# A change to a kernel

A Trainium2 kernel in raw Bass. Each change is traced through the code before it is run; then its result is given, and at the end why.

## The inputs

From the reference program:

~~~python
D_MODEL = 1024
BATCH = 1
SEQ = 256
DEPTH = 1
HEAD_DIM = 64
DIFF_WIDTH = D_MODEL // 2
DIFF_V_DIM = 2 * HEAD_DIM
N_DIFF_HEADS = DIFF_WIDTH // DIFF_V_DIM
MOBA_WIDTH = D_MODEL - DIFF_WIDTH
N_MOBA_HEADS = MOBA_WIDTH // HEAD_DIM
MIX_WIDTH = DIFF_WIDTH + MOBA_WIDTH
DQ_COLS = N_DIFF_HEADS * 2 * HEAD_DIM
DK_COLS = N_DIFF_HEADS * 2 * HEAD_DIM
DV_COLS = N_DIFF_HEADS * DIFF_V_DIM
MQ_COLS = N_MOBA_HEADS * HEAD_DIM
MK_COLS = N_MOBA_HEADS * HEAD_DIM
MV_COLS = N_MOBA_HEADS * HEAD_DIM
IN_WIDTH = DQ_COLS + DK_COLS + DV_COLS + MQ_COLS + MK_COLS + MV_COLS
Q_BLOCK = 128
MOBA_Q_BLOCK = 64
MOBA_BLOCK = 256
MOBA_TOPK = 3
N_BUCKETS = 32
MAX_DISTANCE = 128
N_BIAS_HEADS = N_DIFF_HEADS + N_MOBA_HEADS
N_GROUPS = 4
EXPERTS_PER_GROUP = 8
N_EXPERTS = N_GROUPS * EXPERTS_PER_GROUP
EXPERT_TOPK = 2
EXPERT_FF = D_MODEL // 2
EPS = 1e-6
NEG = -1e30
kernel_name = "hymba_diff_moba_hmoe_block"
_drawn_inputs = setup_inputs
def setup_inputs(seed: int = 0) -> dict:
    key = jax.random.key(seed)
    ks = jax.random.split(key, 24)
    f32 = jnp.float32
    nrm = lambda k, shape, s: jax.random.normal(k, shape, f32) * s
    gain = lambda k, shape: 1.0 + 0.05 * jax.random.normal(k, shape, f32)
    d = D_MODEL
    return {
        "x": nrm(ks[0], (BATCH, SEQ, d), 1.0),
        "c": nrm(ks[1], (BATCH, d), 1.0),
        "w_ada": nrm(ks[2], (DEPTH, d, 6 * d), 0.5 * d ** -0.5),
        "b_ada": nrm(ks[3], (DEPTH, 6 * d), 0.01),
        "pre_mix_gain": gain(ks[4], (DEPTH, d)),
        "post_mix_gain": gain(ks[5], (DEPTH, d)),
        "pre_ffn_gain": gain(ks[6], (DEPTH, d)),
        "post_ffn_gain": gain(ks[7], (DEPTH, d)),
        "w_in": nrm(ks[8], (DEPTH, d, IN_WIDTH), d ** -0.5),
        "lambda_q1": nrm(ks[9], (DEPTH, HEAD_DIM), 0.1),
        "lambda_k1": nrm(ks[10], (DEPTH, HEAD_DIM), 0.1),
        "lambda_q2": nrm(ks[11], (DEPTH, HEAD_DIM), 0.1),
        "lambda_k2": nrm(ks[12], (DEPTH, HEAD_DIM), 0.1),
        "diff_head_gain": gain(ks[13], (DEPTH, DIFF_V_DIM)),
        "w_out": nrm(ks[14], (DEPTH, MIX_WIDTH, d), MIX_WIDTH ** -0.5),
        "rel_bias": nrm(ks[15], (N_BUCKETS, N_BIAS_HEADS), 0.5),
        "w_group": nrm(ks[16], (DEPTH, d, N_GROUPS), d ** -0.5),
        "b_group": nrm(ks[17], (DEPTH, N_GROUPS), 0.01),
        "w_expert": nrm(ks[18], (DEPTH, d, N_EXPERTS), d ** -0.5),
        "b_expert": nrm(ks[19], (DEPTH, N_EXPERTS), 0.01),
        "w_gate": nrm(ks[20], (DEPTH, N_EXPERTS, d, EXPERT_FF), d ** -0.5),
        "w_up": nrm(ks[21], (DEPTH, N_EXPERTS, d, EXPERT_FF), d ** -0.5),
        "w_down": nrm(ks[22], (DEPTH, N_EXPERTS, EXPERT_FF, d), EXPERT_FF ** -0.5),
    }
def setup_inputs(seed=0):
    import zlib
    import numpy as np
    out = dict(_drawn_inputs(seed))
    spreads = {}
    factors = {'post_ffn_gain': 4.15,
     'lambda_q1': 8.0,
     'lambda_k1': 2.767,
     'b_group': 3.262,
     'b_expert': 2.959}
    for name, (base, spread) in spreads.items():
        noise = np.random.default_rng([zlib.crc32(name.encode()), seed]).standard_normal(out[name].shape)
        drawn = base * np.exp(spread * noise) if base else spread * noise
        out[name] = jnp.asarray(drawn.astype(out[name].dtype))
    for name, factor in factors.items():
        out[name] = (out[name] * factor).astype(out[name].dtype)
    return out
~~~

## The kernel

This version passes the check below. Parts that the changes do not touch are left out, as marked.

~~~python
import math
from contextlib import ExitStack
import concourse.bass as bass
from concourse import mybir
P = 128
SEQ, D = 256, 1024
TT = SEQ // P
DC = D // P
HEAD = 64
N_DIFF, N_MOBA = 4, 8
N_BIAS = N_DIFF + N_MOBA
PAIRS = N_DIFF + N_MOBA // 2
N_BUCKETS, MAX_DISTANCE = 32, 128
N_GROUPS, PER_GROUP = 4, 8
N_EXPERTS = N_GROUPS * PER_GROUP
FF = D // 2
# ... lines 17 to 19 left out
UW = 2048
RING = 12
AHEAD = 2
IN_FLIGHT = 3
HALF = 512
UPE = 6
UPT = 2 * UPE
SLOTS = 64
PASSES = SEQ // SLOTS
TURNS = N_EXPERTS // 2
LAST_TWO = TURNS // 2 - 1
ONEHOTS = 2 * TT + 1
HALVED = (3, 5)
# ... lines 33 to 39 stand in the diff
    units = halves[0] + halves[1]
    ada2 = [("ada", a, k) for a in (1, 2) for k in range(DC)]
    between = (3, 2, 3, 8)
    for b in range(2, 6):
# ... lines 44 to 47 left out
UNITS = prologue_units()
BASE = len(UNITS)
UNIT_AT = {u: n for n, u in enumerate(UNITS)}
ADA_ORDER = [u for u in UNITS if u[0] == "ada"]
def slot_of(n):
    return n % RING
def uses_of(n):
    return n // RING + 1
# ... lines 56 to 69 left out
def build(nc, x, c, w_ada, b_ada, pre_mix_gain, post_mix_gain, pre_ffn_gain, post_ffn_gain, w_in,
          lambda_q1, lambda_k1, lambda_q2, lambda_k2, diff_head_gain, w_out, rel_bias,
          w_group, b_group, w_expert, b_expert, w_gate, w_up, w_down, out):
    f32, f32r, bf16, i32 = mybir.dt.float32, mybir.dt.float32r, mybir.dt.bfloat16, mybir.dt.int32
    ALU, ACT, AX = mybir.AluOpType, mybir.ActivationFunctionType, mybir.AxisListType
    ctx = ExitStack()
    with ctx:
        def sb(name, shape, dt=f32, at=ctx):
# ... lines 78 to 84 stand in the diff
        ident = sb("ident", [P, P])
        ones = sb("ones", [P, P])
        ident16 = sb("ident16", [P, P], bf16)
        slot_no = sb("slot_no", [P, SLOTS])
# ... lines 89 to 93 left out
        st = sb("st", [P, 64])
        epsb = sb("epsb", [P, 1])
        hgain = sb("hgain", [P, 1])
        gain2 = sb("gain2", [P, DC])
        scol2 = sb("scol2", [P, DC])
        shcol2 = sb("shcol2", [P, DC])
        wr = sb("wr", [P, DC, N_GROUPS + N_EXPERTS])
# ... lines 101 to 119 left out
        S = sb("S", [P, 2, 2, 3 * P], at=early)
        PT = sb("PT", [P, 2, 3 * P], at=early)
        tabT = sb("tabT", [N_BIAS, N_BUCKETS], at=early)
        line = sb("line", [N_BIAS, 3 * P], at=early)
        gain = sb("gain", [P, 3, D], at=early)
        before = gain[:, 0, 0:P]
        upto = gain[:, 0, P:2 * P]
        qkT = sb("qkT", [P, 16, SEQ], at=early)
        MOD = sb("MOD", [P, 6 * D], at=early)
        hT = sb("hT", [P, DC, SEQ], at=early)
        cR, gainR = PT[0:DC, 1, 0:P], PT[0:DC, 1, P:2 * P]
        scaleR, shiftR = PT[0:DC, 1, 2 * P:3 * P], PT[0:DC, 0, 2 * P:3 * P]
# ... lines 132 to 144 stand in the diff
        GU = sb("GU", [P, 2 * FF])
        YH = sb("YH", [P, D], f32r)
        YL = sb("YL", [P, D], f32r)
        gcol = sb("gcol", [P, 2])
        zeros = SG[:].rearrange("p k s -> p (k s)")[:, 0:256]
        junk = W[0][:, 0:D]
        PS = ctx.enter_context(nc.psum_tensor("PS", [P, 8, 512], f32))
# ... lines 152 to 154 left out
        unit_in = [sem(f"unit_in{s}") for s in range(RING)]
        own_in = {v: sem(f"own_in{v}") for v in TWO_HOMES}
        ada_used, first_used, win_used = sem("ada_used"), sem("first_used"), sem("win_used")
        first_in = {n: sem(f"first_in{n}") for n, unit in enumerate(UNITS) if unit[0] == "first"}
# ... lines 159 to 165 left out
        router_in, hgain_in, line_out, toe_in = (sem(n) for n in ("router_in", "hgain_in", "line_out", "toe_in"))
# ... lines 167 to 175 left out
        out_mm, x2_ready, logit_mm, dve_step = (sem(n) for n in ("out_mm", "x2_ready", "logit_mm", "dve_step"))
# ... lines 177 to 187 left out
        zero_ready, high_ready, mid_ready, h3_ready = (
            sem(n) for n in ("zero_ready", "high_ready", "mid_ready", "h3_ready"))
        rest_ready = [sem(f"rest_ready{t}") for t in range(TT)]
        mod_strips, strips_out, mod_turned, col2_ready, wrs_ready, bias_mm, bias_ready = (
            sem(n) for n in ("mod_strips", "strips_out", "mod_turned", "col2_ready", "wrs_ready", "bias_mm", "bias_ready"))
        hT_low, gain2_in = sem("hT_low"), sem("gain2_in")
# ... lines 194 to 215 left out
        def most_tokens(eng):
            eng.wait_ge(placed, 1)
            return eng.value_load(maxcnt[0:1, 0:1], min_val=0, max_val=SEQ)
        def more_passes(eng, most, one_pass, p=1):
# ... lines 220 to 226 left out
        def turns_before(i, odd, p):
            return i * 2 + (odd + TURNS * p)
        def units_before(i, odd, p, u):
            return i * (2 * UPE) + (UPE * odd + u + TURNS * UPE * p)
        def turn_in_pass(i, odd):
            return odd if isinstance(i, int) and i == 0 else 2
        def is_last(i, odd):
            return isinstance(i, int) and i == LAST_TWO and odd == 1
        def unit_of(u, which):
            return 2 * u + which
        def in_own(odd, v, p):
            return p == 0 and v in (ODD_OWN if odd else EVEN_OWN)
        def home(odd, v, p):
# ... lines 240 to 253 stand in the diff
                    eng.wait_ge(half_in[u][which], 16 * (p + 1))
                elif q == (2 if u in HALVED else 0):
                    unit_arrived(eng, LAST_TWO, 1, unit_of(u, which), p)
        def both_used(eng, units):
            eng.wait_ge(unit_used[0], units)
            eng.wait_ge(unit_used[1], units)
# ... lines 260 to 269 stand in the diff
                k = source.shape[1]
                sp.dma_start(W[slot_of(n)][:].rearrange("p (k f) -> p k f", k=k), source).then_inc(unit_in[slot_of(n)], 16)
            def wait_reader(n):
                kind, a, b = UNITS[n]
                if kind == "first":
                    sp.wait_ge(first_used, FIRST_DONE[a, b])
                    if a == 1:
                        sp.wait_ge(scale_mm, b // 2 + 1)
                elif kind == "ada":
                    sp.wait_ge(ada_used, ADA_ORDER.index(UNITS[n]) + 1)
                elif kind == "win":
                    sp.wait_ge(win_used, 2 * (a + 1))
                else:
                    sp.wait_ge(wout_used if a > 1 else out_mm, 1 if a > 1 else TT)
            for n, (kind, a, b) in enumerate(UNITS):
                if n >= RING:
                    wait_reader(n - RING)
                    sp.wait_ge(unit_in[slot_of(n - IN_FLIGHT)], 16 * uses_of(n - IN_FLIGHT))
                elif n >= AHEAD:
                    sp.wait_ge(unit_in[n - AHEAD], 16)
                if kind == "first":
                    at = a * D + b // 2 * HALF
                    rows = w_ada[0].rearrange("(k p) n -> p k n", p=P)[:, 4 * (b % 2):4 * (b % 2) + 4, at:at + HALF]
                    for pair, landed in ((0, first_in[n]), (1, unit_in[n])):
                        sp.dma_start(W[n][:, 2 * pair * HALF:2 * (pair + 1) * HALF].rearrange("p (k f) -> p k f", k=2),
                                     rows[:, 2 * pair:2 * pair + 2, :]).then_inc(landed, 16)
                elif kind == "ada":
                    load(n, w_ada[0, b * P:(b + 1) * P, a * UW:(a + 1) * UW].rearrange("p (k f) -> p k f", k=1))
                elif kind == "win":
                    load(n, w_in[0].rearrange("(h k p) n -> h p k n", h=2, p=P)[b][:, :, a * 512:(a + 1) * 512])
                else:
# ... lines 301 to 312 stand in the diff
                    sp.wait_ge(mod_turned, 1)
                elif v == ODD_OWN[1]:
                    sp.wait_ge(x2_ready, 1 + TT)
                    sp.wait_ge(mod_mm, 2)
                else:
# ... lines 318 to 325 stand in the diff
                    halves = (slice(0, D), slice(D, 2 * D)) if u in HALVED else (slice(0, 2 * D),)
                    for cols in halves:
                        for which in (0, 1):
                            v = unit_of(u, which)
                            user = TURNS * (p + 1) - 1 - (2 if p == 0 and v in TWO_HOMES else 1)
                            sp.wait_ge(unit_used[which], UPE * user + u + 1)
# ... lines 332 to 338 stand in the diff
                    ready_at_first(v, 1)
                    fetch(v, 1, 2 + v % 2)
                for turn in range(1, RUN_AHEAD + 1):
                    for v in range(UPT):
                        load_unit(turn + 1 if v in TWO_HOMES else turn, v)
                for v in range(UPT):
                    if v not in TWO_HOMES:
                        load_unit(RUN_AHEAD + 1, v)
                for turn in range(RUN_AHEAD + 2, TURNS - 1):
                    for v in range(UPT):
                        load_unit(turn, v)
                last_turn(0)
            def more_pass(p):
                first = TURNS * UPE * p
                for v in range(UPT):
                    sp.wait_ge(unit_used[v % 2], first - UPE + v // 2 + 1)
                    fetch(v, 0, v % 2, p)
                with sp.Fori(1, TURNS - 1) as i:
                    for v in range(UPT):
                        sp.wait_ge(unit_used[v % 2], i * UPE + (first + v // 2 + 1 - UPE))
# ... lines 359 to 363 left out
            for part in range(2 * TT):
                t, cols = part // 2, slice(part % 2 * 512, part % 2 * 512 + 512)
                sp.wait_ge(final_row, part + 1)
                sp.dma_start(out_v[:, t, cols], Hn[:, t, cols]).then_inc(stored, 16)
            sp.wait_ge(stored, 16 * 2 * TT)
        @block.gpsimd
        def _(pool):
            def on_all(row, n):
                return bass.AP(row.tensor, row.offset, [[0, P], [1, n]])
            nc.gpsimd.memset(ones[:], 1.0).then_inc(pool_step, 1)
# ... lines 374 to 386 left out
            nc.gpsimd.memset(MOD[:, 2 * D:], 0.0).then_inc(rest_zero, 1)
# ... lines 388 to 391 left out
            for lo, hi, b in spread:
                nc.gpsimd.tensor_scalar(line[:, P - 1 + lo:P + hi], ones[0:N_BIAS, 0:1].to_broadcast([N_BIAS, hi - lo + 1]),
                                        tabT[:, b:b + 1], None, ALU.mult).then_inc(table_set, 1)
            pool.wait_ge(table_set, len(spread))
            pool.dma_start(line_dram, line[:]).then_inc(line_out, 16)
            pool.wait_ge(line_out, 16)
            pool.wait_ge(unit_in[slot_of(UNIT_AT["win", 2, 1])], 16 * uses_of(UNIT_AT["win", 2, 1]))
            pool.dma_start(toe[:], bass.AP(line_dram.tensor, 0, [[1, P], [3 * P, N_BIAS], [1, SEQ]])).then_inc(toe_in, 16)
# ... lines 400 to 412 stand in the diff
            nc.gpsimd.tensor_copy(ident16[:], ident[:]).then_inc(consts, 1)
            nc.gpsimd.tensor_copy(upto16[:], upto).then_inc(consts, 1)
            nc.gpsimd.tensor_copy(ones16[:], ones[:]).then_inc(consts, 1)
# ... lines 416 to 420 left out
            nc.gpsimd.tensor_tensor(diag, ident[:].rearrange("p (o q) -> p o q", o=1).to_broadcast([P, n, P]),
                                    st[:, 56:56 + n].rearrange("p (n o) -> p n o", o=1).to_broadcast([P, n, P]),
                                    ALU.mult).then_inc(diag_ready, 1)
            pool.wait_ge(gain_in, 32)
            pool.wait_ge(mod_row, 1)
            nc.gpsimd.tensor_tensor(MOD[:, 2 * D:3 * D], MOD[:, 2 * D:3 * D], gain[:, 1, :], ALU.mult).then_inc(gained, 1)
            pool.wait_ge(rms_mm, 2)
# ... lines 428 to 434 stand in the diff
                nc.gpsimd.tensor_copy(cur[:, buf, :, :], PG[:, bass.ds(turn * 2, 2), 0, :]).then_inc(cur_ready, 1)
            def prepare(turn, buf, m, n):
                pool.wait_ge(cur_ready, m)
                if not isinstance(n, int) or n:
                    pool.wait_ge(onehot_ready, n * ONEHOTS)
                if not (isinstance(turn, int) and turn == TURNS - 1):
                    column(turn + 1, 1 - buf)
# ... lines 442 to 445 left out
                nc.gpsimd.tensor_copy(cur16[:, buf, :, :, :], PG[:, bass.ds(turn * 2, 2), 1:4, :]).then_inc(onehot_ready, 1)
            def one_pass(p):
                at = TURNS * p
# ... lines 449 to 453 left out
                else:
                    pool.wait_ge(pass_shift, p)
                    pool.wait_ge(prep_mm, TURNS * p)
                    pool.wait_ge(cur_ready, at)
# ... lines 458 to 471 left out
        def _(act):
            def broadcast(row, n):
                return bass.AP(row.tensor, row.offset, [[0, P], [1, n]])
            with nc.allow_non_contiguous_dma(reason="small columns"):
                act.dma_start(cR, c.rearrange("b (k p) -> (b k) p", p=P)).then_inc(c_in, 16)
                act.dma_start(gainR, pre_mix_gain.rearrange("b (k p) -> (b k) p", p=P)).then_inc(pre_gain_in, 16)
                act.dma_start(scaleR, b_ada[:, D:2 * D].rearrange("b (k p) -> (b k) p", p=P)).then_inc(ada_b_in, 16)
                act.dma_start(shiftR, b_ada[:, 0:D].rearrange("b (k p) -> (b k) p", p=P)).then_inc(ada_b_in, 16)
                for t in range(TT):
                    act.dma_start(X[:, t, :], x[0, t * P:(t + 1) * P, :]).then_inc(x_in[t], 16)
# ... lines 482 to 485 left out
                act.dma_start(MOD[0:1, 2 * D:], b_ada[:, 2 * D:]).then_inc(ada_b_rest, 16)
                act.wait_ge(gain_mm, 1)
                nc.scalar.copy(gcols[:], PS[:, 1, 0:DC]).then_inc(gcol_ready, 1)
            def root_mean(n, source, squares):
                nc.scalar.activation(squares, source, ACT.Square, accum_out=st[:, n:n + 1]).then_inc(stat_sq, 1)
                act.wait_ge(stat_sq, n + 1)
                nc.scalar.activation(st[:, n:n + 1], st[:, n:n + 1], ACT.Sqrt, bias=epsb[:], scale=1.0 / D).then_inc(stat_std, 1)
            act.wait_ge(consts, 1)
            nc.scalar.activation(st[:, 14:15], epsb[:], ACT.Sqrt).then_inc(warm, 1)
# ... lines 495 to 497 left out
            for t in range(TT):
                act.wait_ge(stat_inv, t + 1)
                nc.scalar.mul(Hn[:, t, :], X[:, t, :], st[:, 48 + t:49 + t]).then_inc(h_ready, 1)
            act.wait_ge(xT_mm, 2 * TT)
            for half in range(2):
                act.wait_ge(scale_ready, half + 1)
                act.wait_ge(shift_mm, 2 * half + 1)
                nc.scalar.copy(shcol[:, 4 * half:4 * half + 2], PS[:, 3, 0:2]).then_inc(shift_ready, 1)
# ... lines 506 to 509 left out
            def projection(half):
# ... lines 511 to 513 left out
                if b in (2, 5):
                    nc.scalar.copy(Hn[:, h, (b // 3) * 512:(b // 3) * 512 + 512], bank).then_inc(proj_ready, 1)
# ... lines 516 to 520 left out
            def exps(g):
                act.wait_ge(negmax, 2 * (g + 1))
                for m in range(2):
                    for t, cols in ((0, slice(0, P)), (1, slice(P, 3 * P))):
                        col = 16 + 8 * (g % 2) + 2 * t + m
                        nc.scalar.activation(S[:, g % 2, m, cols], S[:, g % 2, m, cols], ACT.Exp,
                                             bias=st[:, col:col + 1],
                                             accum_out=st[:, col + 4:col + 5]).then_inc(exp_ready, 1)
            def transposed(g):
# ... lines 530 to 533 left out
                nc.scalar.copy(PT[:, 0:maps, :], PS[:, 4:4 + maps, 0:3 * P]).then_inc(pt_ready, 1)
            def outputs(g):
                act.wait_ge(pv_mm, g + 1)
                y = PS[:, value_bank(g), 0:SEQ]
                nc.scalar.copy(qkT[:, output_chunk(g), :], y).then_inc(y_ready, 1)
# ... lines 539 to 551 left out
            nc.scalar.activation(st[:, 10:12], st[:, 8:10], ACT.Exp).then_inc(lam_exp, 1)
# ... lines 553 to 568 left out
            nc.scalar.copy(MOD[:, 2 * D:3 * D], PS[:, 0:2, :].rearrange("p b f -> p (b f)")).then_inc(mod_row, 1)
# ... lines 570 to 572 left out
            transposed(7)
            outputs(6)
            act.wait_ge(sq_mm, 1)
            nc.scalar.activation(st[:, 56:64], PS[:, 7, 0:N_DIFF * TT], ACT.Sqrt, bias=epsb[:],
# ... lines 577 to 583 stand in the diff
                               PS[:, 4 + g, :].rearrange("p (k t) -> p k t", k=4)).then_inc(hT_ready, 1)
            def half_square(n, source, half):
                cols = slice(half * FF, half * FF + FF)
                nc.scalar.activation(sq[:, cols], source[:, cols], ACT.Square, accum_out=st[:, 16 + n:17 + n]).then_inc(stat_sq if half else y_sq, 1)
            def half_root(n, count):
                act.wait_ge(y_sum, count)
                nc.scalar.activation(st[:, n:n + 1], st[:, n:n + 1], ACT.Sqrt, bias=epsb[:], scale=1.0 / D).then_inc(stat_std, 1)
            act.wait_ge(out_mm, 1)
            root_mean(2, OUT[:, 0, :], sq)
            act.wait_ge(x2_ready, 1)
            root_mean(3, X[:, 0, :], sq)
            act.wait_ge(out_half, 1)
# ... lines 596 to 602 stand in the diff
            x2_transposed(0)
            x2_transposed(1)
            act.wait_ge(bias_mm, 1)
            nc.scalar.copy(bias[:], PS[:, 1, 0:36]).then_inc(bias_ready, 1)
            act.wait_ge(stat_sq, 5)
            act.wait_ge(x2_ready, 2)
            half_square(2, X[:, 1, :], 0)
            act.wait_ge(x2_ready, 3)
            half_square(3, X[:, 1, :], 1)
# ... lines 612 to 620 stand in the diff
            nc.scalar.copy(GU[:], PS[:, 2:4, :].rearrange("p b f -> p (b f)")).then_inc(mod_row, 1)
            act.wait_ge(pair_sub, 1)
            nc.scalar.activation(st[:, 44:46], st[:, 44:46], ACT.Exp).then_inc(pair_exp, 1)
            nc.scalar.activation(st[:, 15:16], epsb[:], ACT.Silu).then_inc(warm, 1)
            act.wait_ge(pos_mm, 1)
            def one_pass(p):
                if p:
                    act.wait_ge(scat_mm, TURNS * p)
                def output_high(buf, units):
                    both_used(act, units)
                    nc.scalar.mul(YH[:], PS[:, 2:4, :].rearrange("p b f -> p (b f)"),
                                  gcol[:, buf:buf + 1]).then_inc(yh_ready, 1)
                def tokens(n):
                    act.wait_ge(gather_mm, n * 2 + 1)
                    for k in range(4):
                        nc.scalar.activation(XT[:, k, :], PS[:, 2, k * P:(k + 1) * P], ACT.Identity,
                                             bias=shcol2[:, k:k + 1], scale=scol2[:, k:k + 1]).then_inc(xt_act, 1)
                def gate_half(n):
                    act.wait_ge(gained, 2)
                    both_used(act, n * UPE + 2)
                    nc.scalar.copy(GU[:, 0:FF], PS[:, 0, :]).then_inc(gu_half, 1)
                def up_half(n):
                    both_used(act, n * UPE + 4)
                    nc.scalar.copy(GU[:, FF:2 * FF], PS[:, 1, :]).then_inc(gu_read, 1)
                def last_output(half, units):
# ... lines 646 to 650 left out
                    nc.scalar.mul(YH[:, half * FF:(half + 1) * FF], PS[:, 2 + half, :], gcol[:, 1:2]).then_inc(yh_ready if half else yh_half, 1)
# ... lines 652 to 654 left out
                def slots(n, buf, used, bank=0):
# ... lines 656 to 658 left out
                    nc.scalar.copy(ST[:, buf, :], PS[:, bank, :].bitcast(bf16)[:, 0:SEQ]).then_inc(scatT_ready, 1)
                    for which in (0, 1):
                        rows = slice(which * SLOTS, (which + 1) * SLOTS)
                        nc.scalar.copy(gcol[rows, buf:buf + 1], PS[rows, bank, SEQ + which:SEQ + which + 1]).then_inc(scatT_ready, 1)
                def two(i):
                    for odd in (0, 1):
                        n = turns_before(i, odd, p)
                        turn = turn_in_pass(i, odd)
# ... lines 667 to 680 left out
                nc.scalar.activation(st[:, 14:15], epsb[:], ACT.Sqrt).then_inc(warm, 1)
# ... lines 682 to 688 left out
            act.wait_ge(scat_mm, TURNS)
# ... lines 690 to 693 left out
        def _(dve):
# ... lines 695 to 699 left out
            def ada(n):
                _, a, k = ADA_ORDER[n]
                at = UNIT_AT[ADA_ORDER[n]]
# ... lines 703 to 709 left out
            def first(part, k, half, begin=0, end=HALF):
                at = UNIT_AT["first", part, 2 * half + k // 4]
# ... lines 712 to 725 left out
            for half in range(2):
# ... lines 727 to 738 left out
                nc.vector.scalar_tensor_tensor(scol[:, four], PS[:, 2, 0:4], 1.0, gcols[:, four], ALU.add, ALU.mult).then_inc(scale_ready, 1)
# ... lines 740 to 746 left out
                for k in (4 * half + 2, 4 * half + 3):
                    nc.vector.tensor_scalar(hT[:, k, :], PS[:, 4 + k // 2, (k % 2) * SEQ:(k % 2 + 1) * SEQ],
                                            scol[:, k:k + 1], shcol[:, k:k + 1], ALU.mult, ALU.add).then_inc(hT_dve, 1)
# ... lines 750 to 754 left out
            nc.vector.tensor_reduce(st[:, 8:10], lams[:, 0:2, :], AX.X, ALU.add).then_inc(lam_sum, 1)
# ... lines 756 to 762 left out
            def scores(g):
# ... lines 764 to 767 left out
                for t, cols, j in ((0, slice(0, P), slice(P - 1, None, -1)), (1, slice(P, 3 * P), slice(2 * P - 1, None, -1))):
# ... lines 769 to 773 left out
                    nc.vector.tensor_tensor(S[:, g % 2, :, cols], PS[:, 2:4, cols], bias, ALU.add).then_inc(score_read, 1)
# ... lines 775 to 778 left out
            def probabilities(g):
# ... lines 780 to 786 left out
                for t, cols in ((0, slice(0, P)), (1, slice(P, 3 * P))):
# ... lines 788 to 797 left out
                    if g < N_DIFF:
                        nc.vector.tensor_tensor(S[:, g % 2, 0, cols], S[:, g % 2, 0, cols], S[:, g % 2, 1, cols],
                                                ALU.add).then_inc(prob_ready, 2)
# ... lines 801 to 809 left out
            nc.vector.reciprocal(st[:, 56:64], st[:, 56:64]).then_inc(inv_rms, 1)
            def scale_diff(half):
                dve.wait_ge(rms_mm, half + 1)
                yd = qkT[:, 2 * half:2 * half + 2, :].rearrange("p h t -> p (h t)")
                nc.vector.scalar_tensor_tensor(yd, yd, hgain[:], PS[:, 7, :], ALU.mult, ALU.mult).then_inc(ydiff_ready, 1)
# ... lines 815 to 827 stand in the diff
            dve.wait_ge(stat_sq, 3)
            link(nc.vector.tensor_tensor(Hn[:, 0, :], OUT[:, 0, :], MOD[:, 2 * D:3 * D], ALU.mult))
            inverse(2)
            dve.wait_ge(stat_inv, 3)
            nc.vector.scalar_tensor_tensor(X[:, 0, :], Hn[:, 0, :], st[:, 50:51], X[:, 0, :], ALU.mult, ALU.add).then_inc(x2_ready, 1)
            inverse(3)
            def row_half(half):
                return slice(half * FF, half * FF + FF)
            def row_sum(n):
# ... lines 837 to 839 left out
                nc.vector.tensor_tensor(st[:, n:n + 1], st[:, a:a + 1], st[:, a + 1:a + 2], ALU.add).then_inc(y_sum, 1)
            def scaled_out(half):
                dve.wait_ge(stat_sq if half else y_sq, 5 if half else 1)
                cols = row_half(half)
                return nc.vector.tensor_tensor(Hn[:, 1, cols], OUT[:, 1, cols], MOD[:, 2 * D + half * FF:2 * D + half * FF + FF], ALU.mult)
# ... lines 845 to 849 left out
            for half in range(2):
                cols = row_half(half)
                nc.vector.scalar_tensor_tensor(X[:, 1, cols], Hn[:, 1, cols], st[:, 52:53], X[:, 1, cols],
                                               ALU.mult, ALU.add).then_inc(x2_ready, 1)
            dve.wait_ge(hT_mm, 3)
# ... lines 855 to 866 stand in the diff
            g4 = lambda k: rt[:, k, :, 0:N_GROUPS]
            def spread(v, n):
                return v.rearrange("p (t o) -> p t o", o=1).to_broadcast([P, TT, n])
            def first_index(vals, most, k, n):
                b = rt[:, k, :, 0:n]
                for t in range(TT):
                    last = nc.vector.scalar_tensor_tensor(b[:, t, :], vals[:, t, :], most[:, t:t + 1], num32[:, t, 0:n], ALU.is_equal, ALU.mult)
                link(last)
                link(nc.vector.tensor_reduce(st[:, 46:48], b, AX.X, ALU.min))
# ... lines 876 to 888 left out
            nc.vector.tensor_tensor(g4(0), G, spread(gm, N_GROUPS), ALU.subtract).then_inc(group_sub, 1)
# ... lines 890 to 900 left out
            nc.vector.tensor_tensor(d, m2, m1, ALU.subtract).then_inc(pair_sub, 1)
            o2 = first_of(R[7], m2, 8, N_EXPERTS)
            nc.vector.tensor_tensor(m16[:], o1, o2, ALU.add).then_inc(routed, 1)
# ... lines 904 to 911 left out
            nc.vector.tensor_reduce(maxcnt[:], PS[0:1, 1, 64:64 + N_EXPERTS], AX.X, ALU.max).then_inc(placed, 1)
            def gate_parts():
# ... lines 914 to 924 left out
                for part in range(3):
# ... lines 926 to 929 left out
                    else:
                        nc.vector.tensor_copy(gates(part), R[3]).then_inc(gates_ready, 1)
            def one_pass(p):
                if p:
                    dve.wait_ge(scat_mm, TURNS * p)
                    dve.wait_ge(onehot_ready, ONEHOTS * TURNS * p)
                    nc.vector.tensor_scalar(PG[:, :, 0, :], PG[:, :, 0, :], -float(SLOTS), None, ALU.add).then_inc(pass_shift, 1)
                def output_low(buf, done):
                    dve.wait_ge(yh_ready, done)
                    nc.vector.scalar_tensor_tensor(YL[:], PS[:, 2:4, :].rearrange("p b f -> p (b f)"), gcol[:, buf:buf + 1],
                                                   YH[:].bitcast(f32), ALU.mult, ALU.subtract).then_inc(yl_ready, 1)
                def last_output(half, done):
                    cols = slice(half * FF, (half + 1) * FF)
# ... lines 943 to 960 left out
                def two(i):
                    for odd in (0, 1):
                        n = turns_before(i, odd, p)
                        turn = turn_in_pass(i, odd)
# ... lines 965 to 987 left out
            for t in range(TT):
                inverse(6 + t)
                dve.wait_ge(stat_inv, 7 + t)
                for half in range(2):
                    cols = slice(half * 512, half * 512 + 512)
# ... lines 993 to 995 left out
        def _(pe):
            def arrived(unit):
                at = UNIT_AT[unit]
# ... lines 999 to 1021 left out
            def scale_columns(half):
# ... lines 1023 to 1025 left out
                if half == 0:
                    pe.wait_ge(c_silu, 1)
                    for k in ON_TENSOR:
                        at = UNIT_AT["first", 1, k // 4]
# ... lines 1030 to 1037 left out
            def shift_columns(half):
                pe.wait_ge(scale_ready, half + 1)
                for chunk in range(2):
                    at = 4 * half + 2 * chunk
# ... lines 1042 to 1136 left out
            def weigh_values(g):
# ... lines 1138 to 1147 left out
                else:
                    jobs = []
                    for m in range(2):
                        c0 = 512 + (2 * (g - N_DIFF) + m) * HEAD
                        jobs.append((m, slice(64 * m, 64 * m + 64), Hn[:, 0, c0:c0 + HEAD], Hn[:, 1, c0:c0 + HEAD]))
                for m, rows, v0, v1 in jobs:
                    nc.tensor.matmul(PS[rows, bank, 0:SEQ], v0, PT[:, m, 0:SEQ], start=True, stop=False)
                    last = nc.tensor.matmul(PS[rows, bank, P:SEQ], v1, PT[:, m, SEQ:3 * P], start=False, stop=True)
                last.then_inc(pv_mm, 1)
            def sum_part(a, bank):
                pe.wait_ge(ada_used, DC * (a // 2))
                sum_rows(mod_parts(a), bank)
# ... lines 1160 to 1171 stand in the diff
                    pe.wait_ge(diag_ready, 1)
                else:
                    pe.wait_ge(ydiff_ready, half)
                nc.tensor.matmul(PS[:, 7, :], ones[:], diag[:, 4 * half:4 * half + 4, :].rearrange("p n q -> p (n q)"),
# ... lines 1176 to 1238 left out
            for half in range(2):
                for k in range(4):
                    arrived(("wout", k // 2, 0))
                    wo = W[slot_of(UNIT_AT["wout", k // 2, 0])][:, (k % 2) * D + half * 512:(k % 2) * D + half * 512 + 512]
                    last = nc.tensor.matmul(PS[:, 2 + half, :], qkT[:, output_chunk(k), P:2 * P], wo, start=False, stop=(k == 3))
                last.then_inc(out_mm if half else out_half, 1)
            def turn_over(n, bank):
                for i in range(n):
# ... lines 1247 to 1254 stand in the diff
                for k in range(DC):
                    last = nc.tensor.matmul(lg, hT[:, k, t * P:(t + 1) * P], wrs[:, k, :], start=(k == 0), stop=(k == DC - 1))
                return last
            pe.wait_ge(col2_ready, 2)
            pe.wait_ge(x2_ready, 1)
# ... lines 1260 to 1266 stand in the diff
            turn_over(2, 0)
            for g in (2, 3):
                pe.wait_ge(x2_ready, g)
                transpose_x2(g)
            turn_over(2, 0)
            pe.wait_ge(wrs_ready, 1)
            pe.wait_ge(hT_ready, 2)
            logits_of(0)
            pe.wait_ge(hT_low, 1)
            pe.wait_ge(hT_ready, 3)
            logits_of(1).then_inc(logit_mm, 1)
            pe.wait_ge(x2_ready, 3)
# ... lines 1279 to 1294 left out
            pe.wait_ge(h3_ready, TT)
            def one_pass(p):
                def gather(n, buf, turn):
                    if turn or p:
                        pe.wait_ge(onehot_ready, n * ONEHOTS + 2 * TT)
                    else:
                        pe.wait_ge(first_onehot, 1)
                    if turn == 1 and not p:
                        pe.wait_ge(scatT_ready, 3)
# ... lines 1304 to 1321 stand in the diff
                    turn_over_half(0, gate_turned)
                def transpose_up(n):
                    pe.wait_ge(gu_read, n + 1)
# ... lines 1325 to 1347 left out
                def gate_up(n, i, odd):
# ... lines 1349 to 1351 left out
                    for u in range(4):
# ... lines 1353 to 1358 left out
                        for q in range(4):
# ... lines 1360 to 1369 left out
                            for which in (0, 1):
                                rows = halves_of(which)
# ... lines 1372 to 1376 left out
                def down(n, i, odd):
                    pe.wait_ge(hid_ready, n + 1)
                    for u in (4, 5):
                        for which in (0, 1):
                            unit_arrived(pe, i, odd, unit_of(u, which), p)
                        for q in range(4):
                            k = 2 * (u - 4) + q // 2
                            for which in (0, 1):
                                rows = halves_of(which)
# ... lines 1386 to 1390 left out
                def last_down(n):
                    pe.wait_ge(hid_ready, n + 1)
                    for u in (4, 5):
                        for q in range(4):
                            halves_arrived(pe, u, q, p)
                            k = 2 * (u - 4) + q // 2
                            for which in (0, 1):
                                rows = halves_of(which)
# ... lines 1399 to 1417 left out
                def two(i):
                    for odd in (0, 1):
                        n = turns_before(i, odd, p)
                        turn = turn_in_pass(i, odd)
# ... lines 1422 to 1461 left out
~~~

## The check

Each version is built for the chip and then run in the instruction-level simulator with its race detector on. The run must end, and the outputs must be finite and agree with the reference within bounds. A version can fail by a data race, a semaphore race, a deadlock, NaN or inf, wrong values, a read of memory that it has not written, or a refusal by the build. The simulator fills memory that was never written with NaN and refuses most reads of bytes that still belong to an earlier tile.

## Change 1, to the kernel above

~~~diff
--- before.py
+++ after.py
@@ -33,7 +33,9 @@
 EVEN_OWN = (8, 9, 10, 11)
 ODD_OWN = (0, 1, 2)
 TWO_HOMES = ODD_OWN + EVEN_OWN
-RUN_AHEAD = 6
+RUN_AHEAD = 3
+TAIL_OF = {0: 2, 4: 6, 5: 7, 8: 10, 9: 11}
+JOINED = range(2, TURNS - 2)
 def prologue_units():
     halves = [[("first", part, 2 * half + j) for part in (1, 0) for j in range(2)]
               + [("win", b, half) for b in range(2)] for half in range(2)]
@@ -78,7 +80,13 @@
             return at.enter_context(nc.sbuf_tensor(name, shape, dt))
         def sem(name):
             return ctx.enter_context(nc.semaphore(name))
-        W = [sb(f"W{slot}", [P, UW]) for slot in range(RING)]
+        WP = {v: sb(f"WP{v}", [P, 2 * UW]) for v in TAIL_OF}
+        W = [None] * RING
+        for head, tail in TAIL_OF.items():
+            W[slot_of(BASE + head)] = WP[head][:, 0:UW]
+            W[slot_of(BASE + tail)] = WP[head][:, UW:2 * UW]
+        for v in (1, 3):
+            W[slot_of(BASE + v)] = sb(f"WS{v}", [P, UW])[:]
         X = sb("X", [P, TT, D])
         Hn = sb("Hn", [P, TT, D])
         G2 = sb("G2", [P, D])
@@ -132,13 +140,19 @@
         lams = PT[:, 0, 0:4 * HEAD].rearrange("p (n d) -> p n d", n=4)
         early.close()
         sq = MOD[:, 0:D]
-        modR = MOD[:, 0:HALF]
+        modR = MOD[0:64, 0:D]
         diag = MOD[:, D:2 * D].rearrange("p (n q) -> p n q", n=N_DIFF * TT)
-        V = [sb(f"V{n}", [P, UW]) for n in range(len(EVEN_OWN) + 1)]
+        VP = {v: sb(f"VP{v}", [P, 2 * UW]) for v in EVEN_OWN[0:2]}
+        V = [VP[v][:, 0:UW] for v in EVEN_OWN[0:2]] + [VP[v][:, UW:2 * UW] for v in EVEN_OWN[0:2]]
+        V += [sb("V4", [P, UW])[:]]
         H3 = sb("H3", [P, 3, TT, D], bf16)
         XT = sb("XT", [P, DC, 2 * SLOTS])
+        def in_rows(tile):
+            return tile.rearrange("p (d k) -> p d k", k=DC)
+        def part_rows(part, t):
+            return H3[:, part, t, :].rearrange("p (k d) -> p d k", k=DC)
         SG = sb("SG", [P, FC, 2 * SLOTS])
-        V += [sb("V5", [P, UW]), Hn[:].rearrange("p t d -> p (t d)")]
+        V += [sb("V5", [P, UW])[:], Hn[:].rearrange("p t d -> p (t d)")]
         HT = sb("HT", [P, FC, 2 * SLOTS])
         ST = sb("ST", [P, 2, SEQ], f32r)
         OH = sb("OH", [P, 2, TT, 2 * SLOTS], bf16)
@@ -240,14 +254,26 @@
             return V[(EVEN_OWN + ODD_OWN).index(v)] if in_own(odd, v, p) else W[slot_of(BASE + v)]
         def landing(odd, v, p):
             return own_in[v] if in_own(odd, v, p) else unit_in[slot_of(BASE + v)]
+        def joined(turn, v):
+            return turn in JOINED and any(v in pair for pair in TAIL_OF.items()) and not (turn % 2 and v in ODD_OWN)
+        def landings(turn, v):
+            tails = tuple(TAIL_OF.values())
+            return sum(in_own(t % 2, v, 0) == in_own(turn % 2, v, 0) and not (v in tails and joined(t, v))
+                       for t in range(turn + 1))
         def unit_arrived(eng, i, odd, v, p):
-            if in_own(odd, v, p):
-                eng.wait_ge(own_in[v], i * 16 + 16)
-            elif p == 0 and v in TWO_HOMES:
-                eng.wait_ge(unit_in[slot_of(BASE + v)], i * 16 + 16 * uses_of(BASE + v))
-            else:
-                fills = uses_of(BASE + v) + odd + TURNS * p - (TURNS // 2 if v in TWO_HOMES else 0)
-                eng.wait_ge(unit_in[slot_of(BASE + v)], i * 32 + 16 * fills)
+            if p:
+                first = uses_of(BASE + v) - 1 + max(landings(TURNS - 2 + t, v) for t in range(2) if not in_own(t, v, 0))
+                eng.wait_ge(unit_in[slot_of(BASE + v)], i * 32 + 16 * (first + TURNS * (p - 1) + odd + 1))
+                return
+            before = 0 if in_own(odd, v, 0) else uses_of(BASE + v) - 1
+            if isinstance(i, int):
+                eng.wait_ge(landing(odd, v, 0), 16 * (before + landings(2 * i + odd, v)))
+                return
+            if joined(2 + odd, v) and v not in TAIL_OF:
+                v -= 2
+                before = 0 if in_own(odd, v, 0) else uses_of(BASE + v) - 1
+            first, step = landings(2 + odd, v), landings(4 + odd, v) - landings(2 + odd, v)
+            eng.wait_ge(landing(odd, v, 0), i * (16 * step) + 16 * (before + first - step))
         def halves_arrived(eng, u, q, p):
             for which in (0, 1):
                 if q == 0 and u in HALVED:
@@ -260,10 +286,13 @@
         def unit_source(e, u):
             if u < 4:
                 w = (w_gate, w_up)[u // 2]
-                v = w.rearrange("l e (h p k) f -> h (l e) p (k f)", p=P, h=2)[u % 2]
+                v = w.rearrange("l e (p h k) f -> h (l e) p (k f)", p=P, h=2)[u % 2]
             else:
-                v = w_down.rearrange("l e (h p k) f -> h (l e) p (k f)", p=P, h=2)[u - 4]
+                v = w_down.rearrange("l e (p h k) f -> h (l e) p (k f)", p=P, h=2)[u - 4]
             return v[bass.ds(e, 1)].rearrange("a p f -> (a p) f")
+        def two_units_source(e, u):
+            w = (w_gate, w_up, w_down)[u // 2]
+            return w.rearrange("l e (p k) f -> (l e) p (k f)", p=P)[bass.ds(e, 1)].rearrange("a p f -> (a p) f")
         @block.sync
         def _(sp):
             def load(n, source):
@@ -301,12 +330,15 @@
                     load(n, w_out[0].rearrange("(h k p) n -> h p k n", h=4, p=P)[a])
             def fetch(v, odd, e, p=0):
                 sp.dma_start(home(odd, v, p)[:], unit_source(e, v // 2)).then_inc(landing(odd, v, p), 16)
+            def fetch_two(v, odd, e):
+                tile = VP[v] if in_own(odd, v, 0) else WP[v]
+                sp.dma_start(tile[:], two_units_source(e, v // 2)).then_inc(landing(odd, v, 0), 16)
             def ready_at_first(v, odd):
                 if not in_own(odd, v, 0):
                     wait_reader(BASE + v - RING)
                 elif not odd:
                     sp.wait_ge(pt_mm, PAIRS)
-                    if v > EVEN_OWN[1]:
+                    if v % 2:
                         sp.wait_ge(pv_mm, PAIRS)
                         sp.wait_ge(gained, 1)
                 elif v == ODD_OWN[0]:
@@ -318,8 +350,13 @@
                     sp.wait_ge(h3_ready, TT)
             def load_unit(turn, v):
                 user = turn - (2 if v in TWO_HOMES else 1)
+                if joined(turn, v) and v in TAIL_OF:
+                    return
                 sp.wait_ge(unit_used[v % 2], UPE * user + v // 2 + 1)
-                fetch(v, turn % 2, 2 * turn + v % 2)
+                if joined(turn, v):
+                    fetch_two(v - 2, turn % 2, 2 * turn + v % 2)
+                else:
+                    fetch(v, turn % 2, 2 * turn + v % 2)
             def last_turn(p):
                 e = N_EXPERTS - 2
                 for u in range(UPE):
@@ -332,7 +369,7 @@
                             sp.dma_start(home(1, v, p)[:, cols], unit_source(e + which, u)[:, cols]).then_inc(
                                 landing(1, v, p) if cols is halves[-1] else half_in[u][which], 16)
             def first_pass():
-                for v in range(UPT):
+                for v in (0, 1, 2, 3, 4, 5, 6, 7, 8, 10, 9, 11):
                     ready_at_first(v, 0)
                     fetch(v, 0, v % 2)
                 for v in EVEN_OWN + ODD_OWN:
@@ -400,13 +437,10 @@
             pool.wait_ge(unit_in[slot_of(UNIT_AT["win", 5, 1])], 16 * uses_of(UNIT_AT["win", 5, 1]))
             with nc.allow_non_contiguous_dma(reason="router columns"):
                 pool.dma_start(gain[:, 1, :], on_all(post_mix_gain, D)).then_inc(gain_in, 16)
-                pool.dma_start(gain2[:].rearrange("p (h q) -> p h q", h=2),
-                               pre_ffn_gain.rearrange("l (h p q) -> (l p) h q", p=P, h=2)).then_inc(gain2_in, 16)
+                pool.dma_start(gain2[:], pre_ffn_gain.rearrange("l (p k) -> (l p) k", p=P)).then_inc(gain2_in, 16)
                 pool.dma_start(G2[:], on_all(post_ffn_gain, D)).then_inc(gain_in, 16)
-                for h in range(2):
-                    for w, cols in ((w_group, slice(0, N_GROUPS)), (w_expert, slice(N_GROUPS, None))):
-                        pool.dma_start(wr[:, 4 * h:4 * h + 4, cols],
-                                       w[0].rearrange("(h p q) n -> h p q n", p=P, h=2)[h]).then_inc(router_in, 16)
+                for w, cols in ((w_group, slice(0, N_GROUPS)), (w_expert, slice(N_GROUPS, None))):
+                    pool.dma_start(wr[:, :, cols], w[0].rearrange("(p k) n -> p k n", p=P)).then_inc(router_in, 16)
                 pool.dma_start(brow[:, 0:N_GROUPS], b_group).then_inc(router_in, 16)
                 pool.dma_start(brow[:, N_GROUPS:], b_expert).then_inc(router_in, 16)
             pool.wait_ge(consts, 2)
@@ -428,7 +462,7 @@
             nc.gpsimd.memset(zeros, 0.0).then_inc(zero_ready, 1)
             for t in range(TT):
                 pool.wait_ge(mid_ready, t + 1)
-                nc.gpsimd.tensor_tensor(H3[:, 2, t, :], Hn[:, t, :], H3[:, 1, t, :], ALU.subtract).then_inc(h3_ready, 1)
+                nc.gpsimd.tensor_tensor(part_rows(2, t), in_rows(Hn[:, t, :]), part_rows(1, t), ALU.subtract).then_inc(h3_ready, 1)
             pool.wait_ge(mod_row, 2)
             nc.gpsimd.tensor_tensor(G2[:], G2[:], GU[:], ALU.mult).then_inc(gained, 1)
             def column(turn, buf):
@@ -577,7 +611,7 @@
                                  scale=1.0 / (2 * HEAD)).then_inc(rms_ready, 1)
             outputs(7)
             act.wait_ge(mod_strips, 4)
-            nc.scalar.copy(modR, PS[:, 4, :]).then_inc(strips_out, 1)
+            nc.scalar.copy(modR, PS[0:64, 4:6, :].rearrange("p b f -> p (b f)")).then_inc(strips_out, 1)
             def x2_transposed(g):
                 act.wait_ge(hT_mm, g + 1)
                 nc.scalar.copy(hT[:, 4 * (g % 2):4 * (g % 2) + 4, g // 2 * P:(g // 2 + 1) * P],
@@ -596,7 +630,7 @@
             act.wait_ge(stat_sq, 4)
             half_square(0, OUT[:, 1, :], 0)
             act.wait_ge(stat_inv, 4)
-            nc.scalar.mul(H3[:, 0, 0, :], X[:, 0, :], st[:, 51:52]).then_inc(high_ready, 1)
+            nc.scalar.mul(part_rows(0, 0), in_rows(X[:, 0, :]), st[:, 51:52]).then_inc(high_ready, 1)
             act.wait_ge(out_mm, 2)
             half_square(1, OUT[:, 1, :], 1)
             half_root(4, 1)
@@ -612,9 +646,9 @@
             x2_transposed(3)
             half_root(5, 2)
             act.wait_ge(rest_ready[0], 1)
-            nc.scalar.copy(H3[:, 1, 0, :], Hn[:, 0, :]).then_inc(mid_ready, 1)
+            nc.scalar.copy(part_rows(1, 0), in_rows(Hn[:, 0, :])).then_inc(mid_ready, 1)
             act.wait_ge(rest_ready[1], 1)
-            nc.scalar.copy(H3[:, 1, 1, :], Hn[:, 1, :]).then_inc(mid_ready, 1)
+            nc.scalar.copy(part_rows(1, 1), in_rows(Hn[:, 1, :])).then_inc(mid_ready, 1)
             act.wait_ge(group_sub, 1)
             nc.scalar.activation(rt[:, 0, :, 0:N_GROUPS], rt[:, 0, :, 0:N_GROUPS], ACT.Exp).then_inc(group_exp, 1)
             act.wait_ge(mod_mm, 2)
@@ -815,13 +849,13 @@
             scale_diff(0)
             dve.wait_ge(mod_turned, 1)
             dve.wait_ge(gain2_in, 16)
-            turned = PS[:, 4, :].rearrange("p (q a h o) -> p a h q o", q=4, a=2, h=2)
-            nc.vector.tensor_copy(shcol2[:].rearrange("p (h q) -> p h q", h=2), turned[:, 0, :, :, 0]).then_inc(col2_ready, 1)
-            nc.vector.scalar_tensor_tensor(scol2[:].rearrange("p (h q) -> p h q", h=2), turned[:, 1, :, :, 0], 1.0,
-                                           gain2[:].rearrange("p (h q) -> p h q", h=2), ALU.add, ALU.mult).then_inc(col2_ready, 1)
+            turned = PS[:, 4, :].rearrange("p (k a o) -> p a k o", k=DC, a=2)
+            nc.vector.tensor_copy(shcol2[:], turned[:, 0, :, 0]).then_inc(col2_ready, 1)
+            nc.vector.scalar_tensor_tensor(scol2[:], turned[:, 1, :, 0], 1.0,
+                                           gain2[:], ALU.add, ALU.mult).then_inc(col2_ready, 1)
             scale_diff(1)
             dve.wait_ge(col2_ready, 2)
-            dve.wait_ge(router_in, 96)
+            dve.wait_ge(router_in, 64)
             nc.vector.tensor_tensor(wrs, wr[:], scol2[:].rearrange("p (k o) -> p k o", o=1).to_broadcast([P, DC, N_GROUPS + N_EXPERTS]),
                                     ALU.mult).then_inc(wrs_ready, 1)
             dve.wait_ge(gained, 1)
@@ -855,12 +889,12 @@
             nc.vector.tensor_copy(hT[:, 0:4, P:2 * P], PS[:, 6, :].rearrange("p (k t) -> p k t", k=4)).then_inc(hT_low, 1)
             row_sum(5)
             dve.wait_ge(high_ready, 1)
-            nc.vector.scalar_tensor_tensor(Hn[:, 0, :], X[:, 0, :], st[:, 51:52], H3[:, 0, 0, :], ALU.mult, ALU.subtract).then_inc(rest_ready[0], 1)
+            nc.vector.scalar_tensor_tensor(in_rows(Hn[:, 0, :]), in_rows(X[:, 0, :]), st[:, 51:52], part_rows(0, 0), ALU.mult, ALU.subtract).then_inc(rest_ready[0], 1)
             inverse(5)
             dve.wait_ge(stat_inv, 6)
-            nc.vector.tensor_scalar(H3[:, 0, 1, :], X[:, 1, :], st[:, 53:54], None, ALU.mult).then_inc(high_ready, 1)
+            nc.vector.tensor_scalar(part_rows(0, 1), in_rows(X[:, 1, :]), st[:, 53:54], None, ALU.mult).then_inc(high_ready, 1)
             dve.wait_ge(high_ready, 2)
-            nc.vector.scalar_tensor_tensor(Hn[:, 1, :], X[:, 1, :], st[:, 53:54], H3[:, 0, 1, :], ALU.mult, ALU.subtract).then_inc(rest_ready[1], 1)
+            nc.vector.scalar_tensor_tensor(in_rows(Hn[:, 1, :]), in_rows(X[:, 1, :]), st[:, 53:54], part_rows(0, 1), ALU.mult, ALU.subtract).then_inc(rest_ready[1], 1)
             R = [rt[:, k, :, :] for k in range(10)]
             L = logits[:]
             G, E = L[:, :, 0:N_GROUPS], L[:, :, N_GROUPS:]
@@ -1160,12 +1194,13 @@
             def strips():
                 pe.wait_ge(ada_used, 2 * DC)
                 for n in range(4):
-                    nc.tensor.matmul(PS[32 * n:32 * n + 32, 4, :], ones[:, 0:32], MOD[:, 3 * D + n * HALF:3 * D + (n + 1) * HALF],
+                    rows = slice(n // 2 * 32, n // 2 * 32 + 32)
+                    nc.tensor.matmul(PS[rows, 4 + n % 2, :], ones[:, 0:32], MOD[:, 3 * D + n * HALF:3 * D + (n + 1) * HALF],
                                      start=True, stop=True).then_inc(mod_strips, 1)
             def turn_strips():
                 pe.wait_ge(strips_out, 1)
-                for q in range(4):
-                    last = nc.tensor.transpose(PS[:, 4, q * P:(q + 1) * P], modR[:, q:q + HALF - 3:4], ident[:])
+                for k in range(DC):
+                    last = nc.tensor.transpose(PS[:, 4, k * 64:(k + 1) * 64], modR[:, k:k + D - 7:8], ident[0:64, 0:64])
                 last.then_inc(mod_turned, 1)
             def spread_inverse(half):
                 if half == 0:
@@ -1247,8 +1282,8 @@
                     nc.tensor.matmul(PS[:, bank, 0:P], ident[:], ident[:], start=True, stop=True)
             def transpose_x2(g):
                 for k in range(4):
-                    at = g % 2 * FF + k
-                    last = nc.tensor.transpose(PS[:, 4 + g, k * P:(k + 1) * P], X[:, g // 2, at:at + FF - 3:4], ident[:])
+                    at = g % 2 * 4 + k
+                    last = nc.tensor.transpose(PS[:, 4 + g, k * P:(k + 1) * P], X[:, g // 2, at:at + D - 7:8], ident[:])
                 last.then_inc(hT_mm, 1)
             def logits_of(t):
                 lg = PS[:, 0, t * 36:(t + 1) * 36]
@@ -1260,7 +1295,7 @@
             transpose_x2(0)
             transpose_x2(1)
             pe.wait_ge(stat_sq, 3)
-            pe.wait_ge(router_in, 96)
+            pe.wait_ge(router_in, 64)
             for k in range(DC):
                 nc.tensor.matmul(PS[:, 1, 0:36], shcol2[:, k:k + 1].to_broadcast([P, P]), wr[:, k, :], start=(k == 0), stop=False)
             nc.tensor.matmul(PS[:, 1, 0:36], ones[0:1, :], brow[0:1, :], start=False, stop=True).then_inc(bias_mm, 1)
@@ -1304,18 +1339,17 @@
                     if turn == 2 or p:
                         pe.wait_ge(yl_ready, n - 1)
                     for k in range(DC):
-                        first = k // 4 * FF + k % 4
                         for t in range(TT):
                             for part in range(3):
-                                last = nc.tensor.matmul(PS[:, 2 + k // 4, k % 4 * P:(k % 4 + 1) * P], H3[:, part, t, first:first + FF - 3:4],
+                                last = nc.tensor.matmul(PS[:, 2 + k // 4, k % 4 * P:(k % 4 + 1) * P], H3[:, part, t, k * P:(k + 1) * P],
                                                         OH[:, buf, t, :], start=(t == 0 and part == 0),
                                                         stop=(t == TT - 1 and part == 2))
                         if k % 4 == 3:
                             last.then_inc(gather_mm, 1)
                 def turn_over_half(up, done):
                     for k in range(FC):
-                        first = up * FF + k // 2 * 2 * P + k % 2
-                        last = nc.tensor.transpose(PS[:, up, k * P:(k + 1) * P], GU[:, first:first + 2 * P - 1:2], ident[:])
+                        first = up * FF + k
+                        last = nc.tensor.transpose(PS[:, up, k * P:(k + 1) * P], GU[:, first:first + FF - 3:4], ident[:])
                     last.then_inc(done, 1)
                 def transpose_gate(n):
                     pe.wait_ge(gu_half, n + 1)
~~~

### Trace

**Step 1. The hunks in order.**
- Constants: `RUN_AHEAD` 6 to 3, plus `TAIL_OF` and `JOINED` (turns 2..13).
- `W` becomes slices of five double tiles `WP` and two single tiles.
- `modR` becomes `MOD[0:64, 0:D]`. `V` is cut from `VP[8]` and `VP[9]`. `in_rows` and `part_rows` are new.
- `joined`, `landings` and a new `unit_arrived` set the counts on `own_in` and `unit_in`.
- `unit_source` uses `(p h k)`, and `two_units_source` is added.
- `fetch_two`, `ready_at_first` (`v % 2`), `load_unit` and the order of the first fetches change.
- Pool: `gain2` and `wr` are loaded as `(p k)`, with fewer increments of `router_in`. H3 part 2 is permuted.
- ACT: the `modR` copy reads banks 4 and 5, and the H3 writes are permuted.
- DVE: `turned`, `shcol2`, `scol2`, the `router_in` wait and the H3 writes change.
- PE: `strips`, `turn_strips`, `transpose_x2`, the bias wait, gather slices and `turn_over_half` change.

**Step 2. Are the double tiles laid out as their halves are read?** `two_units_source` gives a gate row of 8*512 = 4096 columns and a down row of 4*1024 = 4096, which is 2*UW. Half h of `(p h k)` is columns h*2048 onward. Head 0 is unit 0 and tail 2 is unit 1 of the same expert. The pairs 4/6, 5/7, 8/10 and 9/11 behave alike. Ten slots plus v = 1 and 3 make twelve distinct slots. `V` is indexed by (8,9,10,11,0,1,2), so 10 is the tail of VP8 and 11 the tail of VP9. The layout agrees.

**Step 3. Do the landing counts agree?** The dynamic i runs over turns 2..13.
- v=6, turn 2, becomes v=4. `landings(2,4)` is 3 and the step is 2, so i=1 waits for before+3: turns 0, 1, 2.
- v=6, turn 14, static, is not joined. Its own landings are t=0, 1, 14, so 3. Turn 15 gives 4.
- v=2, odd, turn 3, stays in its own home with landings 2 and step 1, so i=1 waits 32.
- v=10, even, turn 14, has t=0 and 14, so 32 on `own_in[10]`.
- For p=1, v=10 starts from `landings(15,10)` = 2 and v=6 from 4, each plus one per turn.

These match the increments issued.

**Step 4. Can the pair loads overwrite or deadlock?** A pair is issued at its tail, after `unit_used[v % 2] >= UPE*user + v//2 + 1`. For turn 2, v=2, this is 2, which follows the head's use at 1. Head and tail share parity and the same `user`. With `RUN_AHEAD` 3, the loop loads turns 2, 3, 4 of the two-home units and turns 1, 2, 3 of the others. It then loads turn 4 of the others and turns 5..14 whole. The pair for turn 3, v=6, waits for 16, which is unit 3 of turn 2, whose data was issued in the previous trip. No cycle appears.

**Step 5. Do the first fetches into VP8 and VP9 wait enough?** The old V0 and V1 waited only for `pt_mm`, while V2 and V3 also waited for `pv_mm` and `gained`. Allocation in order puts VP8 over old V0 and V1, holding v=8 and 10, and VP9 over old V2 and V3, holding v=9 and 11. `if v % 2` selects exactly 9 and 11. The bytes keep their old waits. The early tiles before `S` are left out.

**Step 6. Strips.** n=0 and 1 write rows 0:32 of banks 4 and 5 (shift). n=2 and 3 write rows 32:64 (scale). Those are different quadrants, so no `start` clears another group; the Trainium skill's PSUM page puts the zero region at bank and quadrant. ACT waits for `mod_strips` 4 and reads both banks. The slice `k:k+1017:8` has 128 elements, and the [64,128] transpose with `ident[0:64, 0:64]` gives [128,64]. `turned` as (8,2,32) matches. Bank 4 is rewritten after `strips_out`. Who last used bank 5 is partly left out (`value_bank`); the printed `transposed` copy covers both banks in one instruction. `sq` shares `modR`'s bytes, and ACT passes `sq_mm` first.

**Step 7. Router columns.** Two `wr` loads and two `brow` loads give 4*16 = 64, and both printed waits say 64. `gain2`, `wr`, `shcol2` and `scol2` all hold feature 8p+k in column k.

**Step 8. H3 and the hidden layout.** `part_rows` puts tile column 8d+k at k*128+d, and gather reads `k*P:(k+1)*P`, so partition d is feature 8d+k, as the weights expect. The hidden units are read with step 4 from k, matching w_down row 4p+k. The H3 writers read whole rows of `X[:, 1, :]` only after `stat_inv` 6, and that needs both half sums. Those reads are ordered.

**Step 9. Does `transpose_x2` still read only finished columns?** The old slice `g % 2 * FF + k`, step 4, stayed in half g%2. The new one is `X[:, g // 2, at:at + D - 7:8]` with at = 4*(g%2)+k. For g=2, k=0 it reads columns 0, 8, ..., 1016 of `X[:, 1, :]`, so 64 of its 128 columns lie at 512 and above.

The writers, on DVE, are `for half in range(2): ... scalar_tensor_tensor(X[:, 1, cols], ...).then_inc(x2_ready, 1)`. Tile 0 makes `x2_ready` 1, columns 0:512 of tile 1 make it 2, and columns 512:1024 make it 3. ACT's `wait_ge(x2_ready, 2)` before half 0 and 3 before half 1 confirm the meaning.

The PE reader is the unchanged loop `for g in (2, 3): pe.wait_ge(x2_ready, g)` followed by `transpose_x2(g)`. For g=2 it waits for 2, then reads columns whose writer signals only 3. For g=0 and 1, tile 0 is complete at 1, and g=3 waits for 3.

**Step 10. Does another wait order g=2 behind the second half?** Earlier on PE stand `col2_ready` 2, `x2_ready` 1, `stat_sq` 3, `router_in` 64 and the filler `turn_over(2, 0)`. None comes from the second-half write. `stat_sq` 3 is the tile-0 output square, before any tile-1 residual. The engines run independently, so the DVE write of `X[:, 1, 512:1024]` and the PE read have no ordering edge. PE can also read old x there, which would spoil the logits of tokens 128..255, but the unordered access itself comes first.

**Step 11. Weighing.** The pair loads, counts and permutations close. The finding is g=2 of `transpose_x2` reading the second half of X behind a wait that covers only the first half. The missing edge exists on every schedule, and a race detector is expected to report it before any value comparison. Forecast: a data race on SBUF tile X between the DVE residual write and the PE transpose.

Verdict before the run: it fails with a data race (chance of passing: 4 in 100).

### Result

The version failed with a data race.

~~~text
RaceCondition: Single-core race (core 0)
READ(X) without proper synchronization with prior op WRITE(X) which is DVE instruction #165, but this READ is only synchronized with DVE instructions through #164.
Prior Instruction I-2709 : DVE TensorScalarPtr out=[dt.float32@X_set+1536:[[2048, 128], [1, 512]]] in=[dt.float32@Hn_set+1536:[[2048, 128], [1, 512]], dt.float32@st_set+52:[[64, 128], [1, 1]], dt.float32@X_set+1536:[[2048, 128], [1, 512]]] op0=AluOpType.mult reverse0=False op1=AluOpType.add reverse1=False apply_transpose=False is_tensor_scalar_addr=False is_scalar_tensor_tensor=True is_tensor_tensor_scan=False negate_second_output=False  update:S[x2_ready]++1
Current Instruction I-3792 :  PE Matmult wait:S[x2_ready]>=2 out=[dt.float32@PS_set+3072:[[4096, 128], [1, 128]]] in=[dt.float32@ident_set:[[128, 128], [1, 128]], dt.float32@X_set+1024:[[2048, 128], [8, 128]]] start_tensor_calc=True stop_tensor_calc=True is_transpose=True tile_size=(128, 128) tile_position=(0, 0) 
~~~

## Trying a fix

Step 9 found this race. The message's write is DVE #165, the residual into `X_set+1536`, columns 512 on of tile 1. The PE transpose reads `X_set+1024` at step 8 behind `x2_ready` 2, one short. The repair must supply a wait for 3 before `g` is 2.

~~~diff
--- before.py
+++ after.py
@@ -1302,5 +1302,5 @@
             turn_over(2, 0)
             for g in (2, 3):
-                pe.wait_ge(x2_ready, g)
+                pe.wait_ge(x2_ready, 3)
                 transpose_x2(g)
             turn_over(2, 0)
~~~

A wait for 3 covers both half writes of tile 1, for `g` 2 as for `g` 3. No cycle shows: DVE makes both writes before its `wait_ge(hT_mm, 3)`, and the ACT squares of tile 1 wait only for `x2_ready`. Tile 0 is whole at count 1. What remains is a hidden second fault: the bytes under `VP8` and `VP9`, bank 5 under `strips`, or the landing counts, which partly rest on left-out lines. Chance of passing: 83 in 100.

The patched version passed the check.

The patched version passed in the simulator (it was not run on a chip). The patch cures the fault: both transposes now follow both half writes. It gives up only PE's start on g=2 before the second write, which the stride forbids anyway. The forecast's "wait only for `x2_ready`" is false: `act.wait_ge(bias_mm, 1)` and `act.wait_ge(stat_sq, 5)` stand before those squares. PE signals `bias_mm` before the loop, so no cycle follows.

## Why change 1 failed

The deciding rule comes from the code's semaphore counts: a wait orders a read behind the writes that its count covers. A later write needs another edge, and none stood here. The old `at:at + FF - 3:4` with `at = g % 2 * FF + k` kept g=2 inside columns 0..511, so count 2 was enough.

The Trainium skill's architecture overview says engines run in parallel and synchronize only through semaphores. A chip is therefore exposed too (not run).

The trace in hindsight. The forecast of a data race was right. Steps 9 and 10 decided it and hold: step 9 compared the stride's columns with the wait, and step 10 ruled out another printed edge. The patched version keeps the pair loads, the landing counts and the permuted layout, so the doubts of steps 3 to 8 are settled only for the simulator and for the paths that this run took. Step 5 rested partly on left-out early tiles, and step 6 on the partly unseen use of bank 5. The wrong logits in step 10 remain unshown, since the run stopped at the race.

To carry over. When a contiguous half of a row becomes a stride across the whole row, recompute the first and last element read on each trip. Compare them with what each semaphore count says has been written, even where the wait line itself is unchanged.
